# A change to a kernel

A Trainium2 kernel in raw Bass. Each change is traced through the code before it is run; then its result is given, and at the end why.

## The inputs

From the reference program:

~~~python
D_MODEL = 2048
BATCH = 1
SEQ = 256
DEPTH = 2
MIX_WIDTH = D_MODEL
EPS = 1e-6
LRU_WIDTH = MIX_WIDTH // 2
LRU_BLOCKS = 8
LRU_BLOCK_W = LRU_WIDTH // LRU_BLOCKS
CONV_W = 4
LRU_C = 8.0
MLSTM_WIDTH = MIX_WIDTH // 2
MLSTM_HEADS = 4
MLSTM_DV = MLSTM_WIDTH // MLSTM_HEADS
MLSTM_DK = MLSTM_DV // 2
MLSTM_QK = MLSTM_HEADS * MLSTM_DK
MLSTM_CHUNK = 128
AB_IN = 2 * LRU_WIDTH + 2 * MLSTM_QK + 2 * MLSTM_WIDTH + 2 * MLSTM_HEADS
SB_HEADS = 16
SB_HEAD_DIM = MIX_WIDTH // SB_HEADS
SB_BLOCK = 128
FFN_HIDDEN = ((8 * D_MODEL // 3 + 255) // 256) * 256
kernel_name = "hybrid_rglru_mlstm_stickbreaking_adaln"
_drawn_inputs = setup_inputs
def setup_inputs(seed: int = 0) -> dict:
    key = jax.random.key(seed)
    ks = jax.random.split(key, 24)
    f32 = jnp.float32
    ne, no = (DEPTH + 1) // 2, DEPTH // 2
    def nrm(k, shape, scale):
        return jax.random.normal(k, shape, f32) * scale
    u = jax.random.uniform(ks[13], (ne, LRU_WIDTH), f32, 0.9, 0.999)
    mlstm_gate_b = jnp.stack([nrm(ks[14], (ne, MLSTM_HEADS), 0.1),
                              jax.random.uniform(ks[15], (ne, MLSTM_HEADS), f32, 3.0, 6.0)], axis=1)
    return {
        "x": nrm(ks[0], (BATCH, SEQ, D_MODEL), 1.0),
        "c": nrm(ks[1], (BATCH, D_MODEL), 1.0),
        "ada_w": nrm(ks[2], (DEPTH, 2, D_MODEL, 3 * D_MODEL), 0.5 * D_MODEL ** -0.5),
        "ada_b": nrm(ks[3], (DEPTH, 2, 3 * D_MODEL), 0.02),
        "norm_g": 1.0 + nrm(ks[4], (DEPTH, 2, D_MODEL), 0.02),
        "final_g": 1.0 + nrm(ks[5], (D_MODEL,), 0.02),
        "ffn_w1": nrm(ks[6], (DEPTH, D_MODEL, FFN_HIDDEN), D_MODEL ** -0.5),
        "ffn_w3": nrm(ks[7], (DEPTH, D_MODEL, FFN_HIDDEN), D_MODEL ** -0.5),
        "ffn_w2": nrm(ks[8], (DEPTH, FFN_HIDDEN, D_MODEL), FFN_HIDDEN ** -0.5),
        "ab_w_in": nrm(ks[9], (ne, D_MODEL, AB_IN), D_MODEL ** -0.5),
        "ab_w_out": nrm(ks[10], (ne, MIX_WIDTH, D_MODEL), MIX_WIDTH ** -0.5),
        "lru_conv_w": nrm(ks[11], (ne, CONV_W, LRU_WIDTH), CONV_W ** -0.5),
        "lru_conv_b": nrm(ks[12], (ne, LRU_WIDTH), 0.02),
        "lru_gate_w": nrm(ks[16], (ne, 2, LRU_BLOCKS, LRU_BLOCK_W, LRU_BLOCK_W), LRU_BLOCK_W ** -0.5),
        "lru_gate_b": nrm(ks[17], (ne, 2, LRU_WIDTH), 0.02),
        "lru_lambda": jnp.log(u) - jnp.log1p(-u),
        "mlstm_gate_b": mlstm_gate_b,
        "mlstm_norm_g": 1.0 + nrm(ks[18], (ne, MLSTM_WIDTH), 0.02),
        "sb_w_qkv": nrm(ks[19], (no, D_MODEL, 3 * SB_HEADS * SB_HEAD_DIM), D_MODEL ** -0.5),
        "sb_w_out": nrm(ks[20], (no, SB_HEADS * SB_HEAD_DIM, D_MODEL), (SB_HEADS * SB_HEAD_DIM) ** -0.5),
    }
def setup_inputs(seed=0):
    import zlib
    import numpy as np
    out = dict(_drawn_inputs(seed))
    spreads = {}
    factors = {'norm_g': 4.498,
     'final_g': 7.544,
     'lru_conv_b': 8.0,
     'lru_gate_b': 8.0,
     'mlstm_norm_g': 27.36}
    for name, (base, spread) in spreads.items():
        noise = np.random.default_rng([zlib.crc32(name.encode()), seed]).standard_normal(out[name].shape)
        drawn = base * np.exp(spread * noise) if base else spread * noise
        out[name] = __import__('jax').numpy.asarray(drawn.astype(out[name].dtype))
    for name, factor in factors.items():
        out[name] = (out[name] * factor).astype(out[name].dtype)
    return out
~~~

## The kernel

This version passes the check below. Parts that the changes do not touch are left out, as marked.

~~~python
from contextlib import ExitStack
import concourse.bass as bass
from concourse import mybir
ALU = mybir.AluOpType
ACT = mybir.ActivationFunctionType
AX = mybir.AxisListType
F32 = mybir.dt.float32
F32R = mybir.dt.float32r
P = 128
T = 256
D = 2048
KT = D // P
FFN = 5632
FT = FFN // P
EPS = 1e-6
HM = 4
DK = 128
DV = 256
DH = 128
LT = 8
LRU_C = 8.0
GROUPS = [16, 16, 12]
CH = 4
HALF = D // 2
HK = KT // 2
NEVER = -1e30
CREDIT = 4
EARLY = 2 * KT
RSTD_STEP = 1
CONST_STEP = 3
UP = [2 * n // CH for n in GROUPS]
DOWN = KT // CH
FFN_BODIES = sum(UP) + DOWN * len(GROUPS)
# ... lines 34 to 39 left out
BODIES = FFN1 + FFN_BODIES
LAST_UPDATE = [None, OUT0, FFN0 + FFN_BODIES - DOWN, OUT1, BODIES - DOWN]
UPDATES = {"out0": 0, "down0": KT, "out1": KT * 4, "down1": KT * 5}
STORED = {"q": (0, 0, 0, 8, float(DH) ** -0.5), "k": (4, 0, 4, 8, 1.0)}
FULL = ("o", "x_branch", "y_branch")
FULL_UNITS = (2, 2, 2, 2, 2, 3, 1, 2, 1, 2, 2, 2, 1, 1, 1, 1, 1, 2, 2, 2, 2, 2, 2, 2)
FULL_PE = {0: [("gate_sums", None)], 1: [("gate_rows", None)], 3: [("head", 0)], 5: [("head", 1)], 7: [("head", 2)], 9: [("head", 3)],
           11: [("head", 4)], 12: [("lru", 0)], 13: [("head_roots", None)], 14: [("lru", 1)], 15: [("mlstm_out", None)],
           16: [("lru", 2)], 18: [("lru", 3)]}
FULL_ACT_FIRST = {11: [("head", 4)], 13: [("lru_roots", 0)], 15: [("lru_roots", 1)], 17: [("lru_roots", 2)], 18: [("lru_out", 0)],
                  19: [("lru_roots", 3), ("lru_out", 1)], 20: [("lru_out", 2), ("lru_out", 3)], 21: [("lru_out", 4)],
                  22: [("lru_out", 5)], 23: [("lru_out", 6)]}
FULL_ACT = {1: [("gate_rows", None)], 3: [("head", 0)], 5: [("head", 1)], 7: [("head", 2)], 9: [("head", 3)], 12: [("lru", 0)],
            13: [("head_roots", None)], 14: [("lru", 1)], 16: [("mlstm_low", None), ("lru", 2)], 18: [("lru", 3)],
            23: [("lru_out", 7)]}
FULL_DVE = {1: [("gate_sums", None)], 2: [("gate_rows", None)], 4: [("head", 0)], 6: [("head", 1)], 8: [("head", 2)],
# ... lines 56 to 61 left out
FULL_RING = 6
FULL_RINGED = 36
FULL_LOADS = 9
def run_stream(eng, body, between):
    def bodies(first, count, kind, pair=0, units=0, q=0, i0=0):
        with eng.Fori(0, count) as i:
            body(i + first, kind, q, i + i0, i * (units // 2) + pair, units)
    def ffn(first, layer):
        up, down = f"up{layer}", f"down{layer}"
        def group(q, pair, units):
            b = q * (UP[0] + DOWN) + first
            peel = 0 if q else 1
            if peel:
                body(b, up, q, 0, pair, units, True)
            with eng.Fori(peel, UP[0]) as i:
                body(b + i, up, q, i, i + pair, units)
            units = 0 if layer else units
            with eng.Fori(0, DOWN) as i:
                body(b + UP[0] + i, down, q, i, i + (pair + UP[0]), units)
# ... lines 81 to 120 left out
def split_lead(n, s):
    return n + (s + 2) // CH, (s + 2) % CH
def second_width(kind, s, i):
    if "short" in kind and (s < 2 or not isinstance(i, int) or i < DOWN - 1):
        return (GROUPS[2] - HK) * P
    return HALF
def full_units(slot):
    first = EARLY + sum(FULL_UNITS[:slot])
    return range(first, first + FULL_UNITS[slot])
def splits_ahead(n, s, kind, units):
    if kind in FULL:
        return split_lead(n, s)[0] == OUT0
    return units >= 0 or s < 2
def bass_trunk(nc, xT, c_row, wts, ada, ada_b, norm_g, wgate, conv, lru_w, lru_b, lam, gate_b, mnorm_g, out):
    with ExitStack() as ctx:
        def sb(name, shape, dt=F32):
            return ctx.enter_context(nc.sbuf_tensor(name, shape, dt))
        def sem(name):
            return ctx.enter_context(nc.semaphore(name))
        ps = ctx.enter_context(nc.psum_tensor("ps", [P, 8, 512], F32))
        x = sb("x", [P, KT, T])
        with nc.sbuf_tensor("hn_full", [P, KT, T], F32) as hn_full, nc.sbuf_tensor("lru_space", [P, KT, T], F32) as lru_space:
            pass
        hn = sb("hn", [P, KT, 2, T], F32R)
        with nc.sbuf_tensor("mid_space", [P, KT, 2, T], F32) as mid_space:
# ... lines 146 to 148 left out
        with nc.sbuf_tensor("adaw_more", [P, FULL_RING - 2, D], F32) as adaw_more:
            pass
        whigh = sb("whigh", [P, 4, HALF], F32R)
        wlow = sb("wlow", [P, 4, HALF], F32R)
# ... lines 153 to 155 left out
        mod = sb("mod", [P, 12 * KT])
        dots = sb("dots", [P, 8])
        gains = sb("gains", [P, 5, KT])
        slope = sb("slope", [P, KT])
        rstd = sb("rstd", [P, 2])
        warm = sb("warm", [P, 1])
        head2_squares = sb("head2_squares", [P, T])
        ones = sb("ones", [P, P])
        minus = sb("minus", [P, P])
        ident = sb("ident", [P, P])
        tri = sb("tri", [P, P])
        shut = sb("shut", [P, 2, P])
        pick = sb("pick", [P, HM, HM])
        epsb = sb("epsb", [P, 1])
        convw = sb("convw", [P, LT, 5])
        lrub = sb("lrub", [P, 2, LT])
        lamb = sb("lamb", [P, LT])
        lamt = sb("lamt", [P, 4, LT])
        lruc = sb("lruc", [P, 2, LT])
        mng = sb("mng", [P, 8])
        gb = sb("gb", [HM, 2])
        gcol = sb("gcol", [P, 2, HM])
        weight_loaded = [sem(f"weight_loaded{s}") for s in range(CH)]
        ada_loaded = [sem(f"ada_loaded{s}") for s in range(2)]
        more_loaded = [sem(f"more_loaded{s}") for s in range(FULL_RING - 2)]
        names = """c_loaded norm_consts_loaded small_loaded lru_w_loaded stored
            extra_loaded x_squared squares_added start_scaled start_ready start_done qk_summed v_summed v_stored
            high_ready low_ready halves_multiplied chunks_evicted half_added half_stored
            unit_done mod_added c_ready consts_ready pick_ready
            square_step variance_ready std_ready rstd_ready rstd_spread slope_ready scaled_ready
            hn_high_ready hn_ready final_ready
            silu_ready hidden_product hidden_high hidden_ready
            lam_abs lam_exp lam_ready
            gates_summed gate_halves gate_rows forget_abs forget_exp forget_log
            decay_rows gate_cols gate_cols_read m_scores_raw m_weights m_scored m_products m_floor_ready m_den_abs m_normed
            m_squared m_square_summed m_meansq m_roots m_rstd_rows m_rstd_spread m_gated m_out m_high
            conv_tap conv_ready lru_gates_ready lru_tanh lru_decay lru_a_ready lru_in_gated lru_root_in
            lru_roots lru_in lru_state lru_out lru_high mixer_low
                        s_scores s_abs s_exp1 s_log s_softplus s_masked s_logits s_probs
            s_out s_high s_low dve_chain pool_chain""".split()
        S = {n: sem(n) for n in names}
        x_loaded = [sem(f"x_loaded{q}") for q in range(4)]
        O, X, Y = (work[:, i:i + 8, :] for i in (8, 16, 24))
        GW, XC = lru_space[:, 0:8, :], lru_space[:, 8:16, :]
        def flat(ap):
            return ap.rearrange("p a t -> p (a t)")
        def work_tile(i):
            return flat(work[:, bass.ds(i, 1), :])
# ... lines 204 to 208 left out
        def m_square_sum(h):
            return head2_squares[:, :] if h == 2 else work[:, 30 + h, :]
        def lru_gates(n):
            return ps[:, 6 + n % 2, 0:T], ps[:, 6 + n % 2, T:2 * T]
        s_vtok = flat(work[:, 12:16, :]).rearrange("p (j n) -> p j n", j=2)
        def s_soft(w):
            return flat(work[:, 16 + 3 * w:19 + 3 * w, :]).rearrange("p (h n) -> p h n", h=2)
        def s_tmp(w):
            return flat(work[:, 22 + 3 * w:25 + 3 * w, :]).rearrange("p (h n) -> p h n", h=2)
        def row(i):
            return work[0:HM, 24 + i if i < 6 else 26 + i, :]
        gate_sum = work[0:2 * HM, 31, :]
        rstd_row = ps[:, 7, 0:T]
        squares_sum = work[:, 31, :]
        square = work[:, 32, :]
        wg = work[:, 30, 0:8 * KT].rearrange("p (k g) -> p k g", g=8)
        extra = flat(work[:, 16:24, :])
        start_squares = work[:, 0:KT, :]
        rstd_full = work[:, 31, :]
        def mod_vec(i, m=slice(0, KT)):
            return mod[:, i * KT:i * KT + KT][:, m]
        def units_count(v):
            return (v + 1) * KT
        def unit_place(u):
            slot = (u + 2) % 4
            if slot < 2:
                return adaw[:, slot, :], ada_loaded[slot], u // 4
            return raw[:, slot, :], weight_loaded[slot], u // 4
        def full_place(u):
            k = u - EARLY
            slot = k % FULL_RING if k < FULL_RINGED else k % 2
            if slot < 2:
                return adaw[:, slot, :], ada_loaded[slot], EARLY_LOADS + (k // FULL_RING if k < FULL_RINGED
                                                                          else FULL_RINGED // FULL_RING + (k - FULL_RINGED) // 2)
            return adaw_more[:, slot - 2, :], more_loaded[slot - 2], k // FULL_RING
        def start_place(k):
            slot = (k + 2) % 3
            return (extra, S["extra_loaded"]) if slot == 2 else (raw[:, slot, :], weight_loaded[slot])
        EARLY_LOADS = EARLY // 4
        START_LOADS = KT // 3
        ADA_LOADS = EARLY_LOADS + FULL_LOADS - (EARLY + sum(FULL_UNITS)) // 2
        def weight_count(n, s):
            return (n + (EARLY_LOADS if s >= 2 else START_LOADS)) * 16 + 16
        block = ctx.enter_context(nc.Block())
        @block.sync
        def _(sp):
            sp.dma_start(cact[:, :], c_row.to_broadcast([P, D])).then_inc(S["c_loaded"], 16)
            sp.dma_start(mod[:, :], ada_b).then_inc(S["norm_consts_loaded"], 16)
            sp.dma_start(gains[:, :, :], norm_g).then_inc(S["norm_consts_loaded"], 16)
            def load_unit(u):
                place, loaded, _ = full_place(u)
                k = u - EARLY
                if k < 2 or k >= FULL_RINGED + 2:
                    sp.wait_ge(S["unit_done"], u - 2 + 3)
                elif k >= FULL_RING:
                    sp.wait_ge(S["unit_done"], u - FULL_RING + 3)
                sp.dma_start(place, ada[u, :, :]).then_inc(loaded, 16)
            def full_body(n):
                for s in range(CH):
                    sp.wait_ge(S["halves_multiplied"], n * 8 + 2 * s + 2 + CREDIT)
                    sp.dma_start(raw[:, s, :], wts[n * CH + s + CH + KT, :, :]).then_inc(weight_loaded[s], 16)
                    for u in full_units(n * CH + s):
                        ahead = u + FULL_RING
                        if ahead < EARLY + FULL_RINGED + 2:
                            load_unit(ahead)
                        elif u >= EARLY + FULL_RINGED and u + 2 < EARLY + sum(FULL_UNITS):
                            load_unit(u + 2)
            def body(n, kind, q, i, pair, units, fresh=False, inner={}):
                if kind in FULL:
                    return full_body(n)
                for s in range(CH):
                    if units >= 0:
                        sp.wait_ge(S["low_ready"], n * 8 + 2 * s + 2)
                        sp.dma_start(raw[:, s, :], wts[bass.ds(n * CH + s + CH + KT, 1), :, :].rearrange("a p n -> p (a n)"))\
                          .then_inc(weight_loaded[s], 16)
                    for u in range(s * units // CH, (s + 1) * units // CH):
                        sp.wait_ge(S["unit_done"], pair * 2 + u + 1)
                        sp.dma_start(adaw[:, u % 2, :], ada[bass.ds(pair * 2 + u, 1), :, :].rearrange("a p n -> p (a n)"))\
                          .then_inc(ada_loaded[u % 2], 16)
            def between(name, c):
                if name == "prologue":
                    for k in range(KT):
                        for u in (2 * k, 2 * k + 1):
                            place, loaded, reused = unit_place(u)
                            if reused:
                                sp.wait_ge(S["unit_done"], u - 4 + 3)
                            sp.dma_start(place, ada[u, :, :]).then_inc(loaded, 16)
                        if k == 0:
                            for q in range(4):
                                sp.dma_start(x[:, 4 * q:4 * q + 4, :], xT[:, 4 * q:4 * q + 4, :]).then_inc(x_loaded[q], 16)
                        if k >= 3:
                            sp.wait_ge(S["start_done"], k - 2)
                        place, loaded = start_place(k)
                        sp.dma_start(place, wts[k, :, :]).then_inc(loaded, 16)
                    for s in range(CH):
                        if s < 2:
                            sp.wait_ge(S["start_done"], KT - 2 + s)
                        else:
                            sp.wait_ge(S["unit_done"], EARLY - 4 + (s - 2) + 3)
                        sp.dma_start(raw[:, s, :], wts[KT + s, :, :]).then_inc(weight_loaded[s], 16)
                    for u in range(EARLY, EARLY + FULL_RING):
                        load_unit(u)
                if name == "norm" and c == 4:
                    for j in range(4):
                        sp.wait_ge(S["final_ready"], 4 * j + 4)
                        sp.dma_start(out[:, 4 * j:4 * j + 4, :], x[:, 4 * j:4 * j + 4, :]).then_inc(S["stored"], 16)
                    sp.wait_ge(S["stored"], 64)
            run_stream(sp, body, between)
        @block.gpsimd
        def _(pool):
            pool.memset(ones[:, :], 1.0).then_inc(S["pool_chain"], 1)
            pool.memset(minus[:, :], -1.0).then_inc(S["pool_chain"], 1)
            pool.memset(epsb[:, :], EPS).then_inc(S["consts_ready"], 1)
            pool.memset(shut[:, :, :], NEVER).then_inc(S["pool_chain"], 1)
            pool.memset(pick[:, :, :], 0.0).then_inc(S["pool_chain"], 1)
            pool.wait_ge(S["pool_chain"], 4)
# ... lines 325 to 338 left out
                def squared(m):
                    xm = x[:, bass.ds(m, 1), :].rearrange("p a t -> p (a t)")
                    pool.wait_ge(S["chunks_evicted"], m + LAST_UPDATE[norm] * CH + 1 + CREDIT)
                    pool.wait_ge(S["square_step"], m * 2 + done + 1)
                    pool.tensor_tensor(square, xm, xm, ALU.mult).then_inc(S["square_step"], 1)
# ... lines 344 to 348 left out
            def between(name, c):
                if name == "norm":
                    squares(c)
                elif name == "scores":
                    for w in range(2):
                        pool.wait_ge(S["s_softplus"], c * 2 + w + 1)
                        for h in range(2):
                            for block in (slice(0, P), slice(T, T + P)):
                                m = s_soft(w)[:, h, block]
                                pool.affine_select(out=m, in_=m, compare_op=ALU.is_gt, fill=0.0, base=0,
                                                   pattern=[[1, P]], channel_multiplier=-1).then_inc(S["s_masked"], 1)
# ... lines 360 to 366 left out
        def _(act):
            def split(n, s, h, width=HALF):
                if h == 0:
                    act.wait_ge(weight_loaded[s], weight_count(n, s))
                if isinstance(n, int) and n == OUT0 and s < 2:
                    act.wait_ge(S["unit_done"], EARLY + FULL_RINGED + 2)
                else:
                    act.wait_ge(S["halves_multiplied"], n * 8 + 2 * s + h + 1)
                act.activation(whigh[:, (2 * s + h) % 4, 0:width], raw[:, s, h * HALF:h * HALF + width], ACT.Copy)\
                   .then_inc(S["high_ready"], 1)
            def full_body(n, kind, i):
                for s in range(CH):
# ... lines 379 to 394 left out
                    for stage in FULL_ACT.get(slot, ()):
                        between(*stage)
            def body(n, kind, q, i, pair, units, fresh=False, inner={}):
                if kind in FULL:
                    return full_body(n, kind, i)
# ... lines 400 to 416 left out
            def norm(i):
                act.wait_ge(S["consts_ready"], 5)
                act.activation(warm[:, :], epsb[:, :], ACT.Sqrt)
                act.wait_ge(S["variance_ready"], i + 1)
                act.activation(rstd[:, :], ps[:, 7, 0:2], ACT.Sqrt, scale=1.0 / D, bias=epsb[:, 0:1]).then_inc(S["std_ready"], 1)
                if i < 4:
                    for k in range(KT):
                        act.wait_ge(S["scaled_ready"], KT * (i - 1) + k + 1)
                        act.activation(hn[:, k, 0, :], work[:, k, :], ACT.Identity, bias=mod_vec(3 * i)[:, k:k + 1])\
                           .then_inc(S["hn_high_ready"], 1)
            def between(name, c):
# ... lines 428 to 434 left out
                elif name == "norm":
                    norm(c)
                elif name == "prologue":
                    for q in range(4):
                        part = slice(4 * q, 4 * q + 4)
                        act.wait_ge(x_loaded[q], 16)
                        act.activation(start_squares[:, part, :], x[:, part, :], ACT.Square).then_inc(S["x_squared"], 1)
                    act.wait_ge(S["consts_ready"], 5)
                    act.activation(warm[:, :], epsb[:, :], ACT.Sqrt)
                    act.wait_ge(S["variance_ready"], 1)
                    act.activation(rstd_full, ps[:, 7, 0:T], ACT.Sqrt, scale=1.0 / D, bias=epsb[:, 0:1]).then_inc(S["std_ready"], 1)
                    for k in range(KT):
                        if k == CONST_STEP:
                            act.wait_ge(S["lam_abs"], 1)
                            act.activation(lamt[:, 1, :], lamt[:, 0, :], ACT.Exp, scale=-1.0).then_inc(S["lam_exp"], 1)
                        act.wait_ge(S["start_scaled"], k + 1)
                        act.activation(hn_full[:, k, :], hn_full[:, k, :], ACT.Identity, bias=mod_vec(0)[:, k:k + 1])\
                           .then_inc(S["start_ready"], 1)
                    for b in range(4):
                        act.wait_ge(S["qk_summed"], b + 1)
                        act.activation(flat(work[:, 2 * b:2 * b + 2, :]), ps[:, b, :], ACT.Copy).then_inc(S["chunks_evicted"], 1)
                elif name == "gate_rows":
                    act.dma_start(flat(GW), lru_w).then_inc(S["lru_w_loaded"], 16)
                    act.wait_ge(S["forget_abs"], 1)
                    act.activation(row(2), row(1), ACT.Exp, scale=-1.0).then_inc(S["forget_exp"], 1)
                    act.wait_ge(S["forget_exp"], 1)
                    act.activation(row(2), row(2), ACT.Ln, bias=ones[0:HM, 0:1]).then_inc(S["forget_log"], 1)
                elif name == "head":
                    if c:
# ... lines 464 to 480 left out
                elif name == "mlstm_low":
                    for j in range(0, 8, 4):
                        act.wait_ge(S["m_out"], j + 4)
                        act.activation(mid[:, j:j + 4, 0, :], O[:, j:j + 4, :], ACT.Copy).then_inc(S["m_high"], 1)
                elif name == "lru":
                    act.wait_ge(S["lam_ready"], 1)
# ... lines 487 to 505 left out
                elif name == "lru_out":
                    act.wait_ge(S["lru_out"], c + 1)
                    act.activation(mid[:, 8 + c, 0, :], Y[:, c, :], ACT.Copy).then_inc(S["lru_high"], 1)
                elif name == "scores":
                    for w in range(2):
# ... lines 511 to 520 left out
                elif name in ("values", "last_values"):
                    for w in range(2):
                        act.wait_ge(S["s_out"], c * 2 + w + 1)
                        act.activation(mid[:, bass.ds(c * 4 + 2 * w, 2), 0, :],
                                       ps[:, 4 + 2 * w, :].rearrange("p (h t) -> p h t", h=2), ACT.Copy).then_inc(S["s_high"], 1)
            run_stream(act, body, between)
        @block.vector
        def _(dve):
            links = [0]
            def link(ins):
                links[0] += 1
                ins.then_inc(S["dve_chain"], 1)
                dve.wait_ge(S["dve_chain"], links[0])
            def split(n, s, h, width=HALF):
                dve.wait_ge(S["high_ready"], n * 8 + 2 * s + h + 1)
                half = (2 * s + h) % 4
                dve.tensor_tensor(wlow[:, half, 0:width], raw[:, s, h * HALF:h * HALF + width],
                                  whigh[:, half, 0:width].bitcast(F32), ALU.subtract).then_inc(S["low_ready"], 1)
            def add_unit(place, u, first):
                if u == 0 and first is not None:
                    dve.wait_ge(S["mod_added"], first)
                dve.tensor_tensor_reduce(out=place, in0=place, in1=cact[:, :], scale=1.0, scalar=0.0, op0=ALU.mult,
                                         op1=ALU.add, accum_out=dots[:, u:u + 1]).then_inc(S["unit_done"], 1)
            def add_to_mod(first, units):
                dve.wait_ge(S["unit_done"], first + units + 2)
                columns = mod[:, bass.ds(first, units)]
                dve.tensor_tensor(columns, columns, dots[:, 0:units], ALU.add).then_inc(S["mod_added"], units)
            def units_of(pair, units, s):
                for u in range(s * units // CH, (s + 1) * units // CH):
                    dve.wait_ge(ada_loaded[u % 2], (pair + (u // 2 + ADA_LOADS)) * 16 + 16)
                    add_unit(adaw[:, u % 2, :], u, pair * 2)
            def halves_sum(s):
                return ps[:, s, :].rearrange("p (h t) -> p t h", h=2)
            def sum_halves(dst, s):
                dve.tensor_reduce(dst, halves_sum(s), AX.X, ALU.add).then_inc(S["chunks_evicted"], 1)
            def update_x(n, s, kind, q, i):
                norm = {"out0": 0, "down0": 1, "out1": 2, "down1": 3}[kind]
                count = q * KT + i * CH + UPDATES[kind] + s
                m = bass.ds(i * CH + s, 1)
                gate = mod[:, bass.ds(i * CH + (s + (3 * norm + 2) * KT), 1)]
                dve.wait_ge(S["mod_added"], units_count(3 * norm + 2))
                tmp = work[:, 8 + s, :]
                xm = x[:, m, :].rearrange("p a t -> p (a t)")
                dve.scalar_tensor_tensor(tmp, ps[:, s, 0:T], gate, xm, ALU.mult, ALU.add).then_inc(S["half_added"], 1)
                dve.wait_ge(S["half_added"], count + 1)
                dve.scalar_tensor_tensor(xm, ps[:, s, T:2 * T], gate, tmp, ALU.mult, ALU.add).then_inc(S["chunks_evicted"], 1)
            def full_body(n, kind):
                first = full_units(n * CH)[0]
                def unit(u):
                    place, loaded, reused = full_place(u)
                    dve.wait_ge(loaded, reused * 16 + 16)
                    add_unit(place, u - first, first)
# ... lines 573 to 583 left out
                if n == IN0 + 5:
                    between(*FULL_DVE[24][0])
            def body(n, kind, q, i, pair, units, fresh=False, inner={}):
                if kind in FULL:
                    return full_body(n, kind)
# ... lines 589 to 652 left out
            def rstd_of(i):
                dve.wait_ge(S["std_ready"], i + 1)
                dve.reciprocal(rstd[:, :], rstd[:, :]).then_inc(S["rstd_ready"], 1)
                dve.wait_ge(S["rstd_spread"], i)
            def scaled(i, k):
                dve.scalar_tensor_tensor(work[:, k, :], x[:, k, :], slope[:, k:k + 1], rstd_row, ALU.mult, ALU.mult)\
                   .then_inc(S["scaled_ready"], 1)
            def low(i, k):
                dve.wait_ge(S["hn_high_ready"], KT * (i - 1) + k + 1)
                dve.scalar_tensor_tensor(hn[:, k, 1, :], work[:, k, :], mod_vec(3 * i)[:, k:k + 1],
                                         hn[:, k, 0, :].bitcast(F32), ALU.add, ALU.subtract).then_inc(S["hn_ready"], 1)
# ... lines 664 to 680 left out
            def between(name, c):
# ... lines 682 to 725 left out
                elif name == "gate_sums":
                    dve.wait_ge(S["gates_summed"], 1)
                    dve.tensor_copy(gate_sum, ps[0:2 * HM, 4, 0:T])\
                       .then_inc(S["gate_halves"], 1)
                elif name == "gate_rows":
                    dve.wait_ge(S["gate_rows"], 1)
                    dve.tensor_scalar(row(3), ps[0:HM, 4, 0:T], gb[:, 0:1], None, ALU.add)
                    dve.memset(row(4), 0.0)
                    link(dve.tensor_scalar(row(0), ps[0:HM, 4, T:2 * T], gb[:, 1:2], None, ALU.add))
                    dve.scalar_tensor_tensor(row(1), row(0), -1.0, row(0), ALU.mult, ALU.max).then_inc(S["forget_abs"], 1)
                    link(dve.tensor_scalar(row(0), row(0), 0.0, None, ALU.min))
                    dve.wait_ge(S["forget_log"], 1)
                    link(dve.tensor_tensor(row(0), row(0), row(2), ALU.subtract))
                    link(dve.tensor_tensor_scan(row(2), row(0), row(4), 0.0, ALU.add, ALU.add))
# ... lines 740 to 744 left out
                elif name == "head":
                    if c == 0:
                        dve.wait_ge(S["gate_cols"], 1)
                        dve.tensor_copy(gcol[:, :, :], ps[:, 6, 0:2 * HM].rearrange("p (a h) -> p a h", a=2)).then_inc(S["gate_cols_read"], 1)
                    if c:
                        dve.wait_ge(S["m_floor_ready"], c)
# ... lines 751 to 764 left out
                elif name == "gated":
                    dve.wait_ge(S["chunks_evicted"], (IN0 + 1) * CH + CH + CREDIT)
                    dve.wait_ge(S["m_normed"], HM)
                    for v in range(2):
                        o = O[:, v:8:2, :]
                        dve.scalar_tensor_tensor(o, o, 1.0, work[:, 4 * v:4 * v + 4, :], ALU.add, ALU.mult)\
                           .then_inc(S["m_gated"], 1)
                elif name == "head_roots":
                    dve.wait_ge(S["m_roots"], 1)
                    dve.reciprocal(row(6), row(6)).then_inc(S["m_rstd_rows"], 1)
                elif name == "mlstm_out":
                    dve.wait_ge(S["m_rstd_spread"], 1)
# ... lines 777 to 836 left out
        def _(pe):
# ... lines 838 to 882 left out
            def full_body(n):
                for s in range(CH):
                    pe.wait_ge(S["chunks_evicted"], n * CH + s + 1)
                    pe.wait_ge(weight_loaded[s], weight_count(n, s))
                    for k in range(KT):
                        ins = pe.matmul(ps[:, s, 0:T], raw[:, s, k * P:k * P + P], hn_full[:, k, :], start=k == 0, stop=k == KT - 1)
                    ins.then_inc(S["halves_multiplied"], 2)
                    for stage in FULL_PE.get(n * CH + s, ()):
                        between(*stage)
            def start_tile(k):
# ... lines 893 to 906 left out
                if k < KT - 1:
                    ins.then_inc(S["start_done"], 1)
            def body(n, kind, q, i, pair, units, fresh=False, inner={}):
                if kind == "vs":
                    return tokens_body(n, kind, inner)
# ... lines 912 to 917 left out
                for s in range(2 if fresh else 0, CH):
                    pe.wait_ge(S["chunks_evicted"], n * CH + s + 1)
                    for h in range(2):
                        pe.wait_ge(S["low_ready"], n * 8 + 2 * s + h + 1)
                        half = (2 * s + h) % 4
                        for k in range(min(HK, kts - h * HK)):
                            kk = h * HK + k
                            if kind[:4] == "down":
                                if kk >= kts - 4 or kk % 4 == 0:
                                    first = q * GROUPS[0] + int(kind[4]) * FT
                                    pe.wait_ge(S["hidden_ready"], first + (kk + 1 if kk >= kts - 4 else kk + 4))
                            w = slice(k * P, k * P + P)
                            if k % 2:
                                pe.matmul(ps[:, s, T:2 * T], wlow[:, half, w], src[:, kk, 0, :], start=False, stop=False,
                                          skip_group_check=True)
                            ins = pe.matmul(ps[:, s, :], whigh[:, half, w], src[:, kk, :, :], start=kk == 0, stop=kk == kts - 1,
                                            skip_group_check=True)
                            if k % 2 == 0:
                                pe.matmul(ps[:, s, T:2 * T], wlow[:, half, w], src[:, kk, 0, :], start=False, stop=False,
                                          skip_group_check=True)
                        ins.then_inc(S["halves_multiplied"], 1)
                    for stage in inner.get(s, ()):
                        between(*stage)
            def head_row(h):
                return ident[0:HM, h:h + 1].to_broadcast([HM, P])
            def between(name, c):
                if name == "start":
                    pe.sem_inc(S["halves_multiplied"], CREDIT)
                elif name == "prologue":
                    pe.wait_ge(S["consts_ready"], 5)
                    pe.wait_ge(S["squares_added"], 3)
                    for m in range(4):
                        ins = pe.matmul(ps[:, 7, 0:T], ones[:, :], start_squares[:, m, :], start=m == 0, stop=m == 3)
                    ins.then_inc(S["variance_ready"], 1)
                    for k in range(KT):
                        start_tile(k)
                elif name == "norm":
                    for last, squares in enumerate((squares_sum, square)):
                        pe.wait_ge(S["square_step"], 32 * (c - 1) + 31 + last)
                        for j in range(2):
                            ins = pe.matmul(ps[:, 7, j:j + 1], squares[:, j * P:j * P + P], ones[:, 0:1], start=last + j == 0,
                                            stop=last == 1, skip_group_check=True)
                    ins.then_inc(S["variance_ready"], 1)
                    pe.wait_ge(S["rstd_ready"], c + 1)
                    for j in range(2):
                        ins = pe.matmul(rstd_row[:, j * P:j * P + P], rstd[:, j:j + 1].to_broadcast([P, P]), ident[:, :],
                                        start=True, stop=True)
                    ins.then_inc(S["rstd_spread"], 1)
                elif name == "gate_sums":
                    pe.wait_ge(S["small_loaded"], 16 * 6)
                    pe.wait_ge(S["v_stored"], 1)
                    for k in range(KT):
                        ins = pe.matmul(ps[0:2 * HM, 4, 0:T], wg[:, k, :], hn_full[:, k, :], start=k == 0, stop=k == KT - 1)
                    ins.then_inc(S["gates_summed"], 1)
                elif name == "gate_rows":
                    pe.wait_ge(S["gate_halves"], 1)
                    for which in range(2):
                        ins = pe.matmul(ps[0:HM, 4, which * T:which * T + T], ident[0:2 * HM, HM * which:HM * which + HM], gate_sum,
                                        start=True, stop=True)
                    ins.then_inc(S["gate_rows"], 1)
                elif name == "head":
                    def causal(dst, lhs):
                        pe.matmul(dst, lhs[0], m_score[:, 0:T], start=True, stop=False, skip_group_check=True)
                        return pe.matmul(dst[:, P:T], lhs[1], m_score[:, T:T + P], start=False, stop=True, skip_group_check=True)
                    if c == 0:
                        pe.wait_ge(S["decay_rows"], 1)
                        for j in range(2):
                            ins = pe.matmul(ps[:, 6, HM * j:HM * j + HM], row(5)[:, j * P:j * P + P], ident[0:HM, 0:HM],
                                            start=True, stop=True)
                        ins.then_inc(S["gate_cols"], 1)
                        pe.wait_ge(S["chunks_evicted"], CREDIT)
                        pe.wait_ge(S["v_stored"], 4)
                    if c:
                        h = c - 1
                        pe.wait_ge(S["m_scored"], h + 1)
                        if h:
                            pe.wait_ge(S["m_normed"], h)
                        pe.matmul(ps[:, 6, 0:T], head_row(h), row(7), start=True, stop=True, skip_group_check=True)
                        causal(ps[:, 6, T:2 * T], [ones[:, :]] * 2)
                        for v in range(2):
                            col = h * DV + v * P
                            ins = causal(ps[:, 7, v * T:v * T + T], [t[:, col:col + P] for t in vtok])
                        ins.then_inc(S["m_products"], 1)
                    if c < HM:
                        h = c
                        pe.matmul(ps[:, 4, 0:T], head_row(h), row(6), start=True, stop=False, skip_group_check=True)
                        pe.matmul(ps[:, 4, 0:P], ident[:, :], shut[:, 0, :], start=False, stop=True, skip_group_check=True)
                        pe.matmul(ps[:, 4, T:T + P], head_row(h), row(6)[:, P:T], start=True, stop=False, skip_group_check=True)
                        pe.matmul(ps[:, 4, T:T + P], ident[:, :], shut[:, 0, :], start=False, stop=True, skip_group_check=True)
                        q, k = work[:, h, :], work[:, 4 + h, :]
                        pe.matmul(ps[:, 5, 0:T], k[:, 0:P], q, start=True, stop=True)
                        pe.matmul(ps[:, 5, T:T + P], k[:, P:T], q[:, P:T], start=True, stop=True).then_inc(S["m_scores_raw"], 1)
                elif name == "head_roots":
                    pe.wait_ge(S["pick_ready"], HM)
                    pe.wait_ge(S["m_square_summed"], 3)
                    for h in range(3):
                        pe.matmul(ps[0:HM, 4, 0:T], pick[:, h, :], m_square_sum(h), start=h == 0, stop=False, skip_group_check=True)
                    pe.wait_ge(S["m_squared"], 4)
                    for v in range(2):
                        ins = pe.matmul(ps[0:HM, 4, 0:T], pick[:, 3, :], m_square[:, v, :], start=False, stop=v == 1,
                                        skip_group_check=True)
                    ins.then_inc(S["m_meansq"], 1)
                elif name == "mlstm_out":
                    pe.wait_ge(S["m_rstd_rows"], 1)
                    for h in range(HM):
                        ins = pe.matmul(ps[:, 4 + h // 2, h % 2 * T:h % 2 * T + T], head_row(h), row(6), start=True, stop=True)
                    ins.then_inc(S["m_rstd_spread"], 1)
                elif name == "lru":
# ... lines 1026 to 1029 left out
                    else:
                        pe.wait_ge(S["m_normed"], HM)
                    for n in (2 * c, 2 * c + 1):
                        pe.wait_ge(S["conv_ready"], n + 1)
# ... lines 1034 to 1036 left out
                elif name == "scores":
                    pe.wait_ge(S["chunks_evicted"], (c * 3 + (IN1 + 2)) * CH + CREDIT)
                    pe.wait_ge(S["s_low"], c * 2 + 2)
                    for w in range(2):
                        for h in (2 * w, 2 * w + 1):
                            q, k = work[:, h, :], work[:, 4 + h, :]
                            pe.matmul(ps[:, 4 + h, 0:T], k[:, 0:P], q, start=True, stop=False, skip_group_check=True)
                            ins = pe.matmul(ps[:, 4 + h, T:T + P], k[:, P:T], q[:, P:T], start=False, stop=False,
                                            skip_group_check=True)
                        ins.then_inc(S["s_scores"], 1)
                elif name == "sums":
                    for w in range(2):
                        pe.wait_ge(S["s_masked"], (c * 2 + w) * 4 + 4)
                        for h in range(2):
                            z = ps[:, 4 + 2 * w + h, :]
                            soft = s_soft(w)[:, h, :]
                            pe.matmul(z[:, 0:T], tri[:, :], soft[:, 0:T], start=False, stop=False, skip_group_check=True)
                            pe.matmul(z[:, P:T], minus[:, :], soft[:, T:T + P], start=False, stop=False, skip_group_check=True)
                            pe.matmul(z[:, T:T + P], tri[:, :], soft[:, T:T + P], start=False, stop=False, skip_group_check=True)
                            for block in (slice(0, P), slice(T, T + P)):
                                ins = pe.matmul(z[:, block], ident[:, :], shut[:, 1, :], start=False, stop=True, skip_group_check=True)
                        ins.then_inc(S["s_logits"], 1)
                elif name == "values":
                    pe.wait_ge(S["chunks_evicted"], (c * 3 + (IN1 + 3)) * CH + CREDIT)
                    for w in range(2):
                        pe.wait_ge(S["s_probs"], c * 2 + w + 1)
                        for h in range(2):
                            dst = ps[:, 4 + 2 * w, h * T:h * T + T]
                            probs = s_tmp(w)[:, h, :]
                            col = (2 * w + h) * P
                            pe.matmul(dst, s_vtok[:, 0, col:col + P], probs[:, 0:T], start=True, stop=False, skip_group_check=True)
                            ins = pe.matmul(dst[:, P:T], s_vtok[:, 1, col:col + P], probs[:, T:T + P], start=False, stop=True,
                                            skip_group_check=True)
                        ins.then_inc(S["s_out"], 1)
            run_stream(pe, body, between)
def kernel(x, c, ada_w, ada_b, norm_g, final_g, ffn_w1, ffn_w3, ffn_w2, ab_w_in, ab_w_out, lru_conv_w, lru_conv_b,
           lru_gate_w, lru_gate_b, lru_lambda, mlstm_gate_b, mlstm_norm_g, sb_w_qkv, sb_w_out):
    import numpy as np
    import concourse.bacc as bacc
    from concourse.bass_utils import run_bass_kernel_spmd as run
    def chunks(w):
        k, n = w.shape
        return w.reshape(k // P, P, n // P, P).transpose(2, 1, 0, 3).reshape(n // P, P, k)
# ... lines 1080 to 1083 left out
    def put(c):
        wts[at[0]:at[0] + c.shape[0], :, :c.shape[2]] = c
        at[0] += c.shape[0]
    def put_ffn(layer):
        first = 0
        for n in GROUPS:
            cols = slice(first * P, (first + n) * P)
            put(np.stack([chunks(w1[layer][:, cols]), chunks(w3[layer][:, cols])], axis=1).reshape(2 * n, P, D))
            put(chunks(w2[layer][cols]))
            first += n
    def token_chunks(w):
        k, n = w.shape
        return w.reshape(k // 512, 4, P, n // 512, 512).transpose(3, 0, 2, 1, 4).reshape(n * k // (P * D), P, D)
# ... lines 1097 to 1108 left out
    def cols(a, lead):
        a = np.asarray(a).reshape(lead, -1, P)
        return np.ascontiguousarray(a.transpose(2, 0, 1))
    ada = ada_w.reshape(4, D, 3 * D).transpose(0, 2, 1).reshape(12, KT, P, D)
    data = {
        "xT": np.ascontiguousarray(x[0].T.reshape(KT, P, T).transpose(1, 0, 2)),
        "c_row": np.asarray(c).reshape(1, D),
        "wts": wts,
        "ada": np.concatenate([ada[:2].transpose(1, 0, 2, 3).reshape(2 * KT, P, D), ada[2:].reshape(10 * KT, P, D)]),
        "ada_b": cols(ada_b, 1)[:, 0, :],
# ... lines 1119 to 1127 left out
    data = {name: np.ascontiguousarray(a) for name, a in data.items()}
    nc = bacc.Bacc("TRN2", target_bir_lowering=False, num_devices=1)
    args = {name: nc.dram_tensor(name + "_dram", a.shape, mybir.dt.from_np(a.dtype), kind="ExternalInput").ap()
            for name, a in data.items()}
    out = nc.dram_tensor("out_dram", (P, KT, T), F32, kind="ExternalOutput").ap()
# ... lines 1133 to 1136 left out
~~~

## The check

Each version is built for the chip and then run in the instruction-level simulator with its race detector on. The run must end, and the outputs must be finite and agree with the reference within bounds. A version can fail by a data race, a semaphore race, a deadlock, NaN or inf, wrong values, a read of memory that it has not written, or a refusal by the build. The simulator fills memory that was never written with NaN and refuses most reads of bytes that still belong to an earlier tile.

## Change 1, to the kernel above

~~~diff
--- before.py
+++ after.py
@@ -162,9 +162,11 @@
         head2_squares = sb("head2_squares", [P, T])
         ones = sb("ones", [P, P])
         minus = sb("minus", [P, P])
-        ident = sb("ident", [P, P])
+        with nc.sbuf_tensor("ident", [P, P], F32) as ident, nc.sbuf_tensor("shut", [P, 2, P], F32) as shut:
+            pass
+        ident_r = sb("ident_r", [P, P], F32R)
+        shut_r = sb("shut_r", [P, 2, P], F32R)
         tri = sb("tri", [P, P])
-        shut = sb("shut", [P, 2, P])
         pick = sb("pick", [P, HM, HM])
         epsb = sb("epsb", [P, 1])
         convw = sb("convw", [P, LT, 5])
@@ -186,7 +188,7 @@
             hn_high_ready hn_ready final_ready
             silu_ready hidden_product hidden_high hidden_ready
             lam_abs lam_exp lam_ready
-            gates_summed gate_halves gate_rows forget_abs forget_exp forget_log
+            masks_ready gates_summed gate_halves gate_rows forget_abs forget_exp forget_log
             decay_rows gate_cols gate_cols_read m_scores_raw m_weights m_scored m_products m_floor_ready m_den_abs m_normed
             m_squared m_square_summed m_meansq m_roots m_rstd_rows m_rstd_spread m_gated m_out m_high
             conv_tap conv_ready lru_gates_ready lru_tanh lru_decay lru_a_ready lru_in_gated lru_root_in
@@ -221,6 +223,10 @@
         rstd_row = ps[:, 7, 0:T]
         squares_sum = work[:, 31, :]
         square = work[:, 32, :]
+        def masked_blocks(b):
+            return ps[:, b, :].rearrange("p (a t) -> p a t", a=2)[:, :, 0:P]
+        def mask(j):
+            return shut_r[:, j:j + 1, :].to_broadcast([P, 2, P])
         wg = work[:, 30, 0:8 * KT].rearrange("p (k g) -> p k g", g=8)
         extra = flat(work[:, 16:24, :])
         start_squares = work[:, 0:KT, :]
@@ -441,6 +447,8 @@
                         act.activation(start_squares[:, part, :], x[:, part, :], ACT.Square).then_inc(S["x_squared"], 1)
                     act.wait_ge(S["consts_ready"], 5)
                     act.activation(warm[:, :], epsb[:, :], ACT.Sqrt)
+                    act.activation(ident_r[:, :], ident[:, :], ACT.Copy).then_inc(S["masks_ready"], 1)
+                    act.activation(shut_r[:, :, :], shut[:, :, :], ACT.Copy).then_inc(S["masks_ready"], 1)
                     act.wait_ge(S["variance_ready"], 1)
                     act.activation(rstd_full, ps[:, 7, 0:T], ACT.Sqrt, scale=1.0 / D, bias=epsb[:, 0:1]).then_inc(S["std_ready"], 1)
                     for k in range(KT):
@@ -965,6 +973,7 @@
                     ins.then_inc(S["rstd_spread"], 1)
                 elif name == "gate_sums":
                     pe.wait_ge(S["small_loaded"], 16 * 6)
+                    pe.wait_ge(S["masks_ready"], 2)
                     pe.wait_ge(S["v_stored"], 1)
                     for k in range(KT):
                         ins = pe.matmul(ps[0:2 * HM, 4, 0:T], wg[:, k, :], hn_full[:, k, :], start=k == 0, stop=k == KT - 1)
@@ -1001,9 +1010,8 @@
                     if c < HM:
                         h = c
                         pe.matmul(ps[:, 4, 0:T], head_row(h), row(6), start=True, stop=False, skip_group_check=True)
-                        pe.matmul(ps[:, 4, 0:P], ident[:, :], shut[:, 0, :], start=False, stop=True, skip_group_check=True)
                         pe.matmul(ps[:, 4, T:T + P], head_row(h), row(6)[:, P:T], start=True, stop=False, skip_group_check=True)
-                        pe.matmul(ps[:, 4, T:T + P], ident[:, :], shut[:, 0, :], start=False, stop=True, skip_group_check=True)
+                        pe.matmul(masked_blocks(4), ident_r[:, :], mask(0), start=False, stop=True, skip_group_check=True)
                         q, k = work[:, h, :], work[:, 4 + h, :]
                         pe.matmul(ps[:, 5, 0:T], k[:, 0:P], q, start=True, stop=True)
                         pe.matmul(ps[:, 5, T:T + P], k[:, P:T], q[:, P:T], start=True, stop=True).then_inc(S["m_scores_raw"], 1)
@@ -1053,8 +1061,8 @@
                             pe.matmul(z[:, 0:T], tri[:, :], soft[:, 0:T], start=False, stop=False, skip_group_check=True)
                             pe.matmul(z[:, P:T], minus[:, :], soft[:, T:T + P], start=False, stop=False, skip_group_check=True)
                             pe.matmul(z[:, T:T + P], tri[:, :], soft[:, T:T + P], start=False, stop=False, skip_group_check=True)
-                            for block in (slice(0, P), slice(T, T + P)):
-                                ins = pe.matmul(z[:, block], ident[:, :], shut[:, 1, :], start=False, stop=True, skip_group_check=True)
+                            ins = pe.matmul(masked_blocks(4 + 2 * w + h), ident_r[:, :], mask(1), start=False, stop=True,
+                                            skip_group_check=True)
                         ins.then_inc(S["s_logits"], 1)
                 elif name == "values":
                     pe.wait_ge(S["chunks_evicted"], (c * 3 + (IN1 + 3)) * CH + CREDIT)
~~~

### Trace

1. Hunks in order.
 - Allocation: `ident` and `shut` become names released at once. `ident_r` [P,P] and `shut_r` [P,2,P], both F32R, are entered next, and `tri` follows.
 - Semaphore `masks_ready` is added.
 - Helpers: `masked_blocks(b)` gives columns 0-127 and 256-383 of bank b. `mask(j)` gives one row block of `shut_r`, repeated twice by a zero step.
 - ACT prologue: two Copies, each incrementing `masks_ready`.
 - PE `gate_sums`: a wait for `masks_ready` at 2.
 - PE `head`: two mask matmuls into bank 4 become one, issued after both `head_row` matmuls.
 - PE `sums`: the two mask matmuls per head become one, into bank 4+2w+h.

2. Do the released names share bytes with something foreign? `ident` takes 512 bytes per partition and `shut` 1024. The new `ident_r` and `shut_r` take 512 and 1024 in the same order at the same place, as `hn_full` and `hn` do. Each Copy is therefore in place, element onto element, and the total is unchanged. Later fp32 reads such as `ident[0:HM, h:h + 1]` find the rounded bytes: 0 and 1 stay exact, and -1e30 stays about -1e30. No foreign buffer lies there.

3. Are the bytes written before the Copies? ACT runs `act.wait_ge(S["consts_ready"], 5)` just before them. The lines of `squares` and the Pool constants that make up the five are partly left out. `epsb` gives one increment, and PE's prologue relies on the same count. The printed lines show nothing against `ident` and both halves of `shut` being covered.

4. Can PE read while ACT rewrites? `pe.wait_ge(S["masks_ready"], 2)` stands in `gate_sums`, which is slot 0 of `FULL_PE`. The PE users `gate_rows`, `head`, `mlstm_out`, `sums` and the later `norm` stages are issued after it. Before it comes `start_tile`, partly left out; its printed part names no `ident`. Both increments come from ACT, whose queue is FIFO, and only this wait reads the semaphore. The count of 2 means both Copies completed, so the order is closed on the printed lines.

5. Are the operands legal? Stationary `ident_r` is 128 columns of F32R. The moving operand is [P, 2, 128] = 256 columns of F32R with a zero middle step. The output is 256 fp32 inside one 2 KiB bank, dim 0 is the partition, and both inputs have the same dtype. Both were written under their F32R names by ACT. Copy is among the filler functions, so the warmed Sqrt set need not be wrong for it. No refusal is seen.

6. `sums`, w=0, h=0, bank 4. In `scores`, `ps[:, 4 + h, 0:T]` has `start=True`, which clears the bank's bits and sets those of columns 0-255. The next matmul, at T:T+P, has `start=False`, so it overwrites there and sets bits for 256-383. The three `sums` matmuls are all `start=False` and accumulate. The merged mask then meets set bits on 0-127 and 256-383 and adds. At w=1, h=1 the bank is 4+2+1 = 7, the same as `z`. `ins` is still the last matmul, so `s_logits` still follows all of them. This hunk keeps its sums.

7. `head`, c=0, bank 4, the old order:
 - `head_row(h), row(6)` into 0:T with `start=True`;
 - mask into 0:P, which adds;
 - `row(6)[:, P:T]` into T:T+P with `start=True`;
 - mask into T:T+P, which adds.
 The new order puts the second `start=True` before any mask. Does that clear matter? The Trainium skill's PSUM page says `first_mm` clears the written bits of the whole 2 KiB bank in the quadrants written, whichever columns it writes, and leaves the data. After the second start, bits 0-255 are clear and bits 256-383 set.

8. The merged mask has `start=False`. On columns 256-383 it adds, as intended. On columns 0-127 the bits are clear, so it overwrites: `row(6)` for tokens 0-127 is lost and only 0 or -1e30 remains. Columns 128-255 keep their data. The same happens for c=1, 2 and 3, since `if c < HM` runs all four times. `skip_group_check=True` leaves the group check silent. The queue fixes the order, so this is certain on every schedule.

9. What does the loss do? ACT's head lines are left out. The printed names (`m_weights`, `gcol`, `gate_cols` from `row(5)`) indicate an exponential of bank 4 plus a per-source column, where `row(6)` is the per-token stabiliser. Without it a weight for tokens 0-127 would be exp(i_s - F_s), F being the scan in `link(dve.tensor_tensor_scan(row(2), row(0), row(4), 0.0, ALU.add, ALU.add))`.

10. Could the error cancel? A lost per-token factor multiplies numerator and denominator alike, and the per-head RMS normalisation (`m_meansq`, `m_rstd_rows`) removes a remaining scale per token. While everything stays finite, much of the fault could thus vanish. The question becomes the size of exp(i_s - F_s).

11. The gates see a normed input scaled by `norm_g` times 4.498, so preactivations spread by about 4.5. The forget bias is drawn from 3 to 6 per head, and `gate_rows` applies no cap. For a bias near 3.6, the mean of log-sigmoid is about -0.65 per token, so F near token 127 is about -83. For bias 3 it is about -110, and for bias 6 about -35. An i_s of +6 or more and a score of size about 20 come on top. Fp32 overflows near exp(88.7). With four heads, at least one reaching that is likely, though it depends on the draw.

12. Once a weight is inf, `causal(ps[:, 6, T:2 * T], [ones[:, :]] * 2)` gives an infinite (or NaN) denominator, and the value products are inf of either sign or NaN. Inf over inf is NaN, and the normalisation then spreads it over that token's head. It reaches `mid` and the residual `x`.

13. Weighing. Allocation, ordering, operands and the `sums` hunk close. The decisive fault is the second `start=True` in bank 4 ahead of the merged mask: the stabiliser of tokens 0-127 is overwritten in every head. The likely first symptom is overflow of unstabilised exponentials into inf and NaN. Finite wrong values come second; near cancellation by the normalisation remains the small chance of passing. The forecast is NaN or inf.

Verdict before the run: it produces NaN or inf (chance of passing: 9 in 100).

### Result

The version read memory that it had not written, or went out of bounds.

~~~text
RuntimeError: Attempt to read data for sbuf tensor ident (id: 28) accessed memory that's potentially conflicting with
  - ident_r (line 137, 
~~~

## Trying a fix

The message, cut after "(line 137,", says that a read named `ident` touched bytes conflicting with `ident_r`. Change 1 stacked both names on the same bytes, and ACT's Copy rewrites them as `ident_r`. Later PE stages still read `ident`, for example in `gate_rows` and `head_row`. Step 2 wrongly accepted those reads. The cut text does not show whether the in-place Copy or a later read tripped. This repair keeps the fp32 sources apart from their copies and gives PE the live name. The `whigh` space costs nothing more. Its next user, `adaw_more`, is loaded after `start_done`, so the `masks_ready` wait moves ahead of `start_tile`. Steps 7 and 8 hold as well: the second `start=True` clears bank 4's bits before the merged mask, so it becomes False.

~~~diff
--- before.py
+++ after.py
@@ -149,4 +149,6 @@
         with nc.sbuf_tensor("adaw_more", [P, FULL_RING - 2, D], F32) as adaw_more:
             pass
+        with nc.sbuf_tensor("ident", [P, P], F32) as ident, nc.sbuf_tensor("shut", [P, 2, P], F32) as shut:
+            pass
         whigh = sb("whigh", [P, 4, HALF], F32R)
         wlow = sb("wlow", [P, 4, HALF], F32R)
@@ -163,6 +165,4 @@
         ones = sb("ones", [P, P])
         minus = sb("minus", [P, P])
-        with nc.sbuf_tensor("ident", [P, P], F32) as ident, nc.sbuf_tensor("shut", [P, 2, P], F32) as shut:
-            pass
         ident_r = sb("ident_r", [P, P], F32R)
         shut_r = sb("shut_r", [P, 2, P], F32R)
@@ -844,4 +844,5 @@
         @block.tensor
         def _(pe):
+            ident = ident_r[:, :].bitcast(F32)
             def fresh_half(n, kind):
                 src = mid if kind[:3] == "out" else hn
@@ -955,4 +956,5 @@
                     pe.wait_ge(S["consts_ready"], 5)
                     pe.wait_ge(S["squares_added"], 3)
+                    pe.wait_ge(S["masks_ready"], 2)
                     for m in range(4):
                         ins = pe.matmul(ps[:, 7, 0:T], ones[:, :], start_squares[:, m, :], start=m == 0, stop=m == 3)
@@ -974,5 +976,4 @@
                 elif name == "gate_sums":
                     pe.wait_ge(S["small_loaded"], 16 * 6)
-                    pe.wait_ge(S["masks_ready"], 2)
                     pe.wait_ge(S["v_stored"], 1)
                     for k in range(KT):
@@ -1011,5 +1012,5 @@
                         h = c
                         pe.matmul(ps[:, 4, 0:T], head_row(h), row(6), start=True, stop=False, skip_group_check=True)
-                        pe.matmul(ps[:, 4, T:T + P], head_row(h), row(6)[:, P:T], start=True, stop=False, skip_group_check=True)
+                        pe.matmul(ps[:, 4, T:T + P], head_row(h), row(6)[:, P:T], start=False, stop=False, skip_group_check=True)
                         pe.matmul(masked_blocks(4), ident_r[:, :], mask(0), start=False, stop=True, skip_group_check=True)
                         q, k = work[:, h, :], work[:, 4 + h, :]
~~~

The old names are now read only by the two Copies, before other data reaches their bytes, and PE reads the copies through an fp32 view. ACT's Copies do not wait on the moved PE wait, so no cycle forms. In bank 4 the second block overwrites cleared bits and the mask then adds to set bits. The space total is unchanged. The risks are a left-out reader of `ident` on another engine, a left-out user of the `whigh` space, and a refusal of the fp32 view. Chance of passing: 80 in 100.

The patched version passed the check.

The run confirms the patched version as a whole, not any hunk alone; it was not run on a chip. It leaves open whether the in-place Copy or a later read was refused, since both are gone. "The old names are now read only by the two Copies" holds on printed lines only: the Pool lines that fill them are partly left out. That `adaw_more` is the next user of the `whigh` space also holds on printed lines only. PE's variance matmuls can no longer overlap the two Copies.

## Why change 1 failed

The deciding rule is the one behind the message: once bytes are written under a new tensor's name, the simulator refuses most reads of them under the old one, the matmul reads of `ident` here included. Before the change `ident` and `shut` had their own bytes and no second name. For this fault only the checker objects to the PE reads: the values are the same, and by the printed waits the Copies were ordered before `gate_rows`.

The rule for the second fault is the PSUM page's: `first_mm` clears the written bits of the whole bank. Before the change the mask for columns 0-127 was added ahead of the second start, so the clear cost nothing. With the change that `start=True` would harm a trn2 chip (not run); `start=False` removes it, because the first start already left the bits of columns 256-383 clear.

The trace in hindsight. The forecast was wrong: it named NaN or inf, and the run stopped on a refused read. Step 2 should have decided it. It saw that `ident` is still read after the Copy, yet let that pass with "Later fp32 reads such as `ident[0:HM, h:h + 1]` find the rounded bytes". Its comparison with `hn_full` missed that the printed reads of `hn_full` belong to the prologue and full bodies, while the printed writes of `hn` come in `norm` and `low`, for the norms after the first.

Step 13's "Allocation, ordering, operands and the `sums` hunk close" is false for allocation. Steps 7 and 8 found a real second fault by the PSUM page, which the failing run did not reach and the patched version mends unseen. Steps 9 to 12, on its symptom, rested on left-out ACT lines and estimates; they stay open.

To carry over. When a buffer is released and its bytes are rewritten under a new tensor name, list every later read that still uses the old name: the simulator refuses most such reads, even where the values are unchanged.
